# A change to a kernel

A Trainium2 kernel in Tile. Each change is traced through the code before it is run; then its result is given, and at the end why.

## The inputs

From the reference program:

~~~python
D_MODEL = 1024
BATCH = 1
SEQ = 1024
DEPTH = 1
NSA_HEADS = 8
NSA_KV_HEADS = 2
NSA_GROUP = NSA_HEADS // NSA_KV_HEADS
HEAD_DIM = 64
CMP_BLOCK = 32
CMP_STRIDE = 16
CMP_HIDDEN = 256
SEL_BLOCK = 64
SEL_TOPK = 8
WINDOW = 256
WIN_QBLOCK = 128
FORCE_SCORE = 1.0e4
RET_HEADS = 4
RET_QK_DIM = 64
RET_V_DIM = 128
RET_CHUNK = 128
D_FF = 4 * D_MODEL
ROPE_THETA = 10000.0
EPS = 1e-6
NEG_INF = -1.0e30
NSA_Q_DIM = NSA_HEADS * HEAD_DIM
NSA_KV_DIM = NSA_KV_HEADS * HEAD_DIM
NSA_GATE_DIM = 3 * NSA_HEADS
RET_QK_WIDTH = RET_HEADS * RET_QK_DIM
RET_V_WIDTH = RET_HEADS * RET_V_DIM
MIX_WIDTH = NSA_Q_DIM + RET_V_WIDTH
IN_SIZES = [NSA_Q_DIM, NSA_KV_DIM, NSA_KV_DIM, NSA_KV_DIM, NSA_KV_DIM, NSA_KV_DIM, NSA_KV_DIM,
            NSA_GATE_DIM, RET_QK_WIDTH, RET_QK_WIDTH, RET_V_WIDTH, RET_V_WIDTH]
IN_WIDTH = sum(IN_SIZES)
kernel_name = "hybrid_nsa_retention_sqrelu"
_drawn_inputs = setup_inputs
def setup_inputs(seed: int = 0) -> dict:
    key = jax.random.key(seed)
    ks = jax.random.split(key, 16)
    nrm = lambda k, shape, s: jax.random.normal(k, shape, jnp.float32) * s
    L = DEPTH
    return {
        "x": nrm(ks[0], (BATCH, SEQ, D_MODEL), 1.0),
        "ln1_w": 1.0 + nrm(ks[1], (L, D_MODEL), 0.02),
        "w_in": nrm(ks[2], (L, D_MODEL, IN_WIDTH), D_MODEL ** -0.5),
        "q_norm_w": 1.0 + nrm(ks[3], (L, HEAD_DIM), 0.02),
        "k_norm_w": 1.0 + nrm(ks[4], (L, 3, HEAD_DIM), 0.02),
        "cmp_pe_k": nrm(ks[5], (L, CMP_BLOCK, HEAD_DIM), 0.02),
        "cmp_pe_v": nrm(ks[6], (L, CMP_BLOCK, HEAD_DIM), 0.02),
        "cmp_wk1": nrm(ks[7], (L, CMP_BLOCK * HEAD_DIM, CMP_HIDDEN), (CMP_BLOCK * HEAD_DIM) ** -0.5),
        "cmp_wk2": nrm(ks[8], (L, CMP_HIDDEN, HEAD_DIM), CMP_HIDDEN ** -0.5),
        "cmp_wv1": nrm(ks[9], (L, CMP_BLOCK * HEAD_DIM, CMP_HIDDEN), (CMP_BLOCK * HEAD_DIM) ** -0.5),
        "cmp_wv2": nrm(ks[10], (L, CMP_HIDDEN, HEAD_DIM), CMP_HIDDEN ** -0.5),
        "ret_norm_w": 1.0 + nrm(ks[11], (L, RET_HEADS, RET_V_DIM), 0.02),
        "w_out": nrm(ks[12], (L, MIX_WIDTH, D_MODEL), MIX_WIDTH ** -0.5),
        "ln2_w": 1.0 + nrm(ks[13], (L, D_MODEL), 0.02),
        "w_up": nrm(ks[14], (L, D_MODEL, D_FF), D_MODEL ** -0.5),
        "w_down": nrm(ks[15], (L, D_FF, D_MODEL), D_FF ** -0.5),
    }
def setup_inputs(seed=0):
    import zlib
    import numpy as np
    out = dict(_drawn_inputs(seed))
    spreads = {}
    factors = {'ln1_w': 2.973,
     'q_norm_w': 8.0,
     'k_norm_w': 8.0,
     'cmp_pe_k': 26.662,
     'cmp_pe_v': 64.0,
     'ret_norm_w': 6.565,
     'ln2_w': 9.545}
    for name, (base, spread) in spreads.items():
        noise = np.random.default_rng([zlib.crc32(name.encode()), seed]).standard_normal(out[name].shape)
        drawn = base * np.exp(spread * noise) if base else spread * noise
        out[name] = __import__('jax').numpy.asarray(drawn.astype(out[name].dtype))
    for name, factor in factors.items():
        out[name] = (out[name] * factor).astype(out[name].dtype)
    return out
~~~

## The kernel

This version passes the check below. Parts that the changes do not touch are left out, as marked.

~~~python
import itertools
import math
from contextlib import ExitStack, nullcontext
import numpy as np
import concourse.bass as bass
import concourse.tile as tile
from concourse import mybir
from concourse._compat import with_exitstack
F32 = mybir.dt.float32
F32R = mybir.dt.float32r
I32 = mybir.dt.int32
AF = mybir.ActivationFunctionType
ALU = mybir.AluOpType
AX = mybir.AxisListType
PSUM = bass.MemoryType.PSUM
DRAM = bass.MemoryType.DRAM
S = 1024
D = 1024
NK = 8
NH = 8
NT = 8
FF = 4096
# ... lines 23 to 32 stand in the diff
RETW = 22
NVEC = 26
def weave(main, side, ratio):
    due = 0.0
    for _ in main:
        due += ratio
        while due >= 1.0:
            due -= 1.0
            if next(side, "end") == "end":
                due = -1e9
    for _ in side:
        pass
def blend(a, b, side, ratio):
    due = 0.0
    while True:
        x, y = next(a, "end"), next(b, "end")
        if x == "end" and y == "end":
            return
        due += ratio
        while due >= 1.0:
            due -= 1.0
            next(side, None)
def alternate(a, b):
    while True:
        x, y = next(a, "end"), next(b, "end")
        if x == "end" and y == "end":
            return
        yield
def staggered(gens):
    old = iter(())
    for g in gens:
        for step in g:
            yield
            if step == "tail":
                break
            next(old, None)
        yield from old
        old = g
    yield from old
def chain(*gens):
    for g in gens:
        yield from g
@with_exitstack
def hybrid_layer(ctx, tc, xT, x, wfm, wv, vecs, pe, w1, w2, w_out, w_up, w_down,
                 ident_d, bones_d, tabs, cmask_d, cau_d, win_d, tri_d, rowm_d, selc_d, out):
    nc = tc.nc
    dram = ctx.enter_context(tc.tile_pool(name="dram", bufs=1, space=DRAM))
    top = ctx.enter_context(tc.tile_pool(name="top", bufs=1))
    cst = ctx.enter_context(tc.tile_pool(name="cst", side="right", bufs=1))
    anchor = []
    def paced():
        return tc.issue_after(anchor[0]) if anchor else nullcontext()
    banks = ctx.enter_context(tc.tile_pool(name="banks", reuse_waits="tile", bufs=1, space=PSUM))
    class Ring:
        def widen(self):
            self.banks = itertools.cycle(BANKS["A2"] + BANKS["S2"][:2])
        def __init__(self, name):
            self.banks = itertools.cycle(BANKS[name])
        def tile(self, shape, dtype, name, tag=None):
            return banks.tile(shape, dtype, name=name, tag=f"bank{next(self.banks)}")
    def const(name, src, shape, pool):
        t = pool.tile(shape, F32, name=name)
        nc.gpsimd.dma_start(t, src)
        return t
    vec = top.tile([128, NVEC], F32, name="vec")
    nc.sync.dma_start(vec, vecs)
    ones = top.tile([128, 128], F32, name="ones")
    nc.vector.memset(ones, 1.0)
    dC = dram.tile([128, 2, 2, S + 64], F32R, name="dC")
    dK = dram.tile([128, 2, 2, S], F32R, name="dK")
    dQ = [dram.tile([128, 2, 2, S], F32R, name=f"dQ{g}") for g in range(2)]
    dRQ = dram.tile([128, 2, 2, S], F32R, name="dRQ")
    dRK = dram.tile([128, 2, 2, S], F32R, name="dRK")
# ... lines 106 to 111 stand in the diff
    nr1 = cst.tile([128, NT], F32, name="nr1")
    r1sq64 = cst.tile([128, NT], F32, name="r1sq64")
    gates = cst.tile([128, NT, 24], F32, name="gates")
    kcy = cst.tile([128, 2, 2, 64], F32R, name="kcy")
    vcs = [cst.tile([128, 2, 2, 64], F32R, name=f"vcs{g}") for g in range(2)]
    def head(d, h, part):
        return d[32 * h:32 * h + 32, part]
    def move(dst, src, q=None):
        return (q or nc.sync).dma_start(dst.bitcast(F32), src.bitcast(F32)).ins
    def fetch(tile, d, h, ts, swap=0):
        for part in range(2):
            at = 64 * (part ^ swap)
            move(tile[at:at + 64], head(d, h, part)[:, :, ts])
    def sub_lo(lo, src, hi, eng=nc.vector):
        eng.tensor_tensor(lo, src, hi.bitcast(F32), op=ALU.subtract)
    def rsqrt(pool, v, shape, tag):
        y = pool.tile(shape, F32, name=tag + "_y", tag=tag + "_y")
        a = pool.tile(shape, F32, name=tag + "_a", tag=tag + "_a")
        nc.vector.tensor_scalar(y.bitcast(I32), v.bitcast(I32), scalar1=-0.5, scalar2=1597463007.0,
                                op0=ALU.mult, op1=ALU.add)
        for n in range(3):
            nc.vector.tensor_tensor(a, y, y, op=ALU.mult)
            nc.vector.scalar_tensor_tensor(a, a, -0.5, v, op0=ALU.mult, op1=ALU.mult)
            nc.vector.scalar_tensor_tensor(v if n == 2 else y, a, 1.5, y, op0=ALU.add, op1=ALU.mult)
    st = ExitStack()
    xp = st.enter_context(tc.tile_pool(name="xp", reuse_waits="tile", bufs=1))
    wp = st.enter_context(tc.tile_pool(name="wp", reuse_waits="tile", bufs=WBUF))
    stage = ExitStack()
    sb = stage.enter_context(tc.tile_pool(name="sb", reuse_waits="tile", bufs=2))
    xhi = [xp.tile([128, S], F32R, name=f"xhi{k}") for k in range(NK)]
    xlo = [xp.tile([128, S], F32R, name=f"xlo{k}") for k in range(NK)]
    order = [("C", 0), ("C", 2), ("KW", 0), ("C", 1), ("C", 3), ("KW", 1), ("KW", 2), ("KW", 3)] + [
        (n, c) for n in ("V", "Q0", "Q1", "RQ", "RK", "RG0", "RVA", "RVB", "RG1") for c in range(4)]
    chunks = {}
    def ahead():
        if len(chunks) < len(order):
            key = order[len(chunks)]
            chunks[key] = load_chunk(*key)
    def load_chunk(name, c):
        shape = [128, 4, 128] if name in TAB else [128, 2, 280 if name == "V" else 256]
        n = shape[1] * shape[2]
        src = wv[c] if name == "V" else wfm[PIECES.index(name), c]
        raw = wp.tile([128, 560], F32, name=f"wr_{name}{c}", tag="wraw", bufs=RBUF)
        hi = wp.tile([128, 560], F32R, name=f"wh_{name}{c}", tag="whi")
        lo = wp.tile([128, 560], F32R, name=f"wl_{name}{c}", tag="wlo")
        nc.sync.dma_start(raw[:, :n], src)
        nc.scalar.copy(hi[:, :n], raw[:, :n])
        sub_lo(lo[:, :n], raw[:, :n], hi[:, :n], nc.vector if name in ("C", "KW") else nc.gpsimd)
        return [w[:, :n].rearrange("p (k c) -> p k c", k=shape[1]) for w in (hi, lo)]
    def prep_x(k):
        raw = xr.tile([128, S], F32, name=f"xraw{k}", tag="raw")
        for h in range(2):
            ts = slice(512 * h, 512 * h + 512)
            nc.sync.dma_start(raw[:, ts], xT[k][:, ts])
            nc.scalar.activation(xhi[k][:, ts], raw[:, ts], AF.Copy, scale=vec[:, k:k + 1])
            nc.vector.scalar_tensor_tensor(xlo[k][:, ts], raw[:, ts], vec[:, k:k + 1], xhi[k][:, ts].bitcast(F32),
                                           op0=ALU.mult, op1=ALU.subtract)
        return raw
    def add_squares(k, raw, acc):
        sq = acc if k == 0 else xr.tile([128, S], F32, name=f"xsq{k}", tag="xsq", bufs=2)
        nc.scalar.activation(sq, raw, AF.Square)
        if k:
            nc.vector.tensor_tensor(acc, acc, sq, op=ALU.add)
    def stats(acc):
        ssum = pms.tile([128, NT], F32, name="ssum", tag="pt")
        for t in range(NT):
            nc.tensor.matmul(ssum[:, t:t + 1], acc[:, 128 * t:128 * t + 128], ones[:, 0:1], start=True, stop=True)
        nc.vector.tensor_scalar(r1, ssum, scalar1=1.0 / D, scalar2=EPS, op0=ALU.mult, op1=ALU.add)
        rsqrt(cst, r1, [128, NT], "r1n")
        nc.vector.tensor_tensor(r1sq, r1, r1, op=ALU.mult)
        nc.vector.tensor_scalar(nr1, r1, scalar1=-1.0, scalar2=None, op0=ALU.mult)
        nc.vector.tensor_scalar(r1sq64, r1sq, scalar1=1.0 / 64, scalar2=None, op0=ALU.mult)
    def mm3(ps, name, t, k, half):
        wh, wl = (w[:, k % 4] for w in chunks[name, 2 * t + k // 4])
        ts = slice(half * 512, half * 512 + 512)
        nc.tensor.matmul(ps, wh, xhi[k][:, ts], start=k == 0, stop=False)
        nc.tensor.matmul(ps, wh, xlo[k][:, ts], start=False, stop=False)
        nc.tensor.matmul(ps, wl, xhi[k][:, ts], start=False, stop=k == NK - 1)
# ... lines 190 to 196 left out
    def drain_rope(name, half, pA, pB):
        t0 = half * 4
        ts = slice(half * 512, half * 512 + 512)
# ... lines 200 to 202 left out
        t2 = sb.tile([128, 512], F32, name=f"t2_{name}{half}", tag="t2", bufs=1)
        t3 = sb.tile([128, 512], F32, name=f"t3_{name}{half}", tag="t3")
        t4 = sb.tile([128, 512], F32, name=f"t4_{name}{half}", tag="t4", bufs=1)
        if name in WCOL:
            raw = sb.tile([128, 2, 512], F32, name=f"raw_{name}{half}", tag="raw")
            sq = sb.tile([128, 2, 512], F32, name=f"sq_{name}{half}", tag="sq", bufs=1)
            for j, p in ((0, pA), (1, pB)):
                nc.scalar.copy(raw[:, j], p)
                nc.scalar.activation(sq[:, j], p, AF.Square)
            ss = pms.tile([128, 4, 4], F32, name=f"ss_{name}{half}", tag="pt")
            nc.gpsimd.tensor_tensor(sq[:, 0], sq[:, 0], sq[:, 1], op=ALU.add)
            for t in range(4):
                nc.tensor.matmul(ss[:, t], sq[:, 0, t * 128:(t + 1) * 128], bones, start=True, stop=True)
            s = sb.tile([128, 4, 4], F32, name=f"s_{name}{half}", tag="s")
            nc.vector.tensor_tensor(s, ss, r1sq64[:, t0:t0 + 4, None].broadcast_to([128, 4, 4]),
                                    op=ALU.mult)
            nc.vector.tensor_scalar(s, s, scalar1=EPS, scalar2=None, op0=ALU.add)
            rsqrt(sb, s, [128, 4, 4], "sn")
            nc.vector.scalar_tensor_tensor(
                s, s, -0.125 if name[0] == "Q" else 1.0,
                r1[:, t0:t0 + 4, None].broadcast_to([128, 4, 4]), op0=ALU.mult, op1=ALU.mult)
# ... lines 224 to 231 left out
            wa, wb = vec[:, WCOL[name]:WCOL[name] + 1], vec[:, WCOL[name] + 1:WCOL[name] + 2]
            a, b = raw[:, 0], raw[:, 1]
            nc.vector.tensor_tensor(a, a, bc, op=ALU.mult)
            nc.vector.tensor_tensor(b, b, bc, op=ALU.mult)
            for o, u, w, tb in ((t1, a, wa, cos), (t2, b, wb, sin), (t3, b, wb, cos), (t4, a, wa, sin)):
                nc.vector.scalar_tensor_tensor(o, u, w, tb, op0=ALU.mult, op1=ALU.mult)
        else:
            for o, u, tb in ((t1, pA, cos), (t4, pA, sin), (t2, pB, sin), (t3, pB, cos)):
                nc.vector.tensor_tensor(o, u, tb, op=ALU.mult)
        nc.vector.tensor_tensor(t1, t1, t2, op=ALU.subtract)
        nc.vector.tensor_tensor(t3, t3, t4, op=ALU.add)
        dst = {"C": dC, "KW": dK, "Q0": dQ[0], "Q1": dQ[1], "RQ": dRQ, "RK": dRK}[name]
        for j, o in ((0, t1), (1, t3)):
            stg = sb.tile([128, 2, 512], F32R, name=f"stg_{name}{half}{j}", tag="stg", bufs=SB)
            nc.scalar.copy(stg[:, 0], o)
            sub_lo(stg[:, 1], o, stg[:, 0])
            move(dst[:, :, j, ts], stg, nc.gpsimd)
    def fm_piece(name, pp=None):
        load_tables(name)
        pp = pp or {}
        for t in range(2):
            for h in range(2):
                if (t, h) in pp:
                    continue
                p = pp[t, h] = pacc.tile([128, 512], F32, name=f"a_{name}{t}{h}", tag="acc")
                for k in range(NK):
# ... lines 258 to 260 left out
                    if k % 2:
                        yield
                if t:
                    drain_rope(name, h, pp[0, h], p)
                    yield
    def tm_piece(name):
        n = 280 if name == "V" else 256
        for t in range(NT):
            p = pacc.tile([128, 512], F32, name=f"a_{name}{t}", tag="acc")
            tk = slice(t * 128, t * 128 + 128)
            for k in range(NK):
                wh, wl = (c[:, k % 2, :n] for c in chunks[name, k // 2])
                with paced():
                    nc.tensor.matmul(p[:, :n], xhi[k][:, tk], wh, start=k == 0, stop=False)
                    nc.tensor.matmul(p[:, :n], xhi[k][:, tk], wl, start=False, stop=False)
                    nc.tensor.matmul(p[:, :n], xlo[k][:, tk], wh, start=False, stop=k == NK - 1)
                if k % 2 and t == 7:
                    ahead()
                if k % 2:
                    yield
# ... lines 281 to 307 left out
    def compress():
# ... lines 309 to 314 left out
        for j in range(2):
            for kv in range(2):
                dst, src = [w[:, kv, :, j] for w in (w2h, w2l)], w2r[:, kv]
                if kv == 0:
                    dst = [w.rearrange("p f (i j) -> p f i j", j=2) for w in dst]
                    src = src.rearrange("p f (j i) -> p f i j", j=2)
                nc.scalar.copy(dst[0], src)
                sub_lo(dst[1], src, dst[0])
        for kv in range(2):
            ext = cp.tile([128, 2, 2, S + 64], F32R, name=f"ext{kv}", tag="ext", bufs=1)
            for g in range(2):
                for hl in range(2):
                    src = head(dC, 2 * kv + g, hl)
# ... lines 328 to 330 left out
            for hf in range(2):
                ps = pcp.tile([128, 2, 2, 66], F32, name=f"cps{kv}{hf}", tag="pt")
                for i in range(16):
                    if i % 4 == 0:
                        raw = cp.tile([128, 4, 128], F32, name=f"w1r{kv}{hf}{i}", tag="w1r", bufs=3)
# ... lines 336 to 339 left out
                        wh = cp.tile([128, 4, 128], F32R, name=f"w1h{kv}{hf}{i}", tag="w1h", bufs=3)
                        wl = cp.tile([128, 4, 128], F32R, name=f"w1l{kv}{hf}{i}", tag="w1l", bufs=3)
# ... lines 342 to 348 left out
                lo = cp.tile([128, 2, 66], F32, name=f"clo{kv}{hf}", tag="clo")
# ... lines 350 to 383 left out
    def retention(h, hf):
        half = slice(512 * hf, 512 * hf + 512)
# ... lines 386 to 402 left out
        for i in range(2):
# ... lines 404 to 429 left out
            for e in range(2):
                if c:
                    nc.tensor.matmul(yc[:, e], rq[:, t0 + 128 * e:t0 + 128 * e + 128], sh, start=True, stop=False)
                for kt in range(e + 1):
                    cs = slice(256, 384) if kt else slice(128 * e, 128 * e + 128)
# ... lines 435 to 468 left out
        for _ in range(2):
# ... lines 470 to 480 left out
    with ExitStack() as s1:
        pacc = Ring("A1")
        pcp = Ring("C1")
        pms = Ring("M1")
        first = [("C", 0, 0), ("C", 1, 0), ("KW", 0, 0), ("C", 0, 1), ("C", 1, 1), ("KW", 0, 1)][:5]
        ps = {f: pacc.tile([128, 512], F32, name="a_%s%d%d" % f, tag="acc") for f in first}
        with tc.tile_pool(name="xr", side="right", reuse_waits="tile", bufs=XBUF) as xr:
            acc = xr.tile([128, S], F32, name="xacc", bufs=1)
            for k in range(NK):
                for _ in range({0: 1, 2: 3, 4: 2}.get(k, 0)):
                    ahead()
                raw = prep_x(k)
# ... lines 493 to 516 left out
        with tc.tile_pool(name="cp", reuse_waits="tile", bufs=2) as cp:
# ... lines 518 to 520 left out
        ak = late.enter_context(tc.tile_pool(name="ak", side="right", reuse_waits="tile", bufs=3))
        ae = late.enter_context(tc.tile_pool(name="ae", side="right", reuse_waits="tile", bufs=1))
        def load_k(g, half):
            out = []
            ts = slice(512 * half, 512 * half + 512)
# ... lines 526 to 547 left out
        for half in range(2):
            keys[0, half] = load_k(0, half)
        qs = {0: load_q(0, 3)}
        for half in range(2):
# ... lines 552 to 560 left out
    def attention(other):
# ... lines 562 to 613 left out
        def scores(g, J, r, q, res):
            h = 4 * g + r
            ks, kw = ([keys.get((g, half), (None, None))[br] for half in range(2)] for br in range(2))
            sm = ap.tile([128, 3, 2, 2], F32, name=f"rs{J}{h}", tag="rs", bufs=4)
            mn = ap.tile([128, 2, 3], F32, name=f"mn{J}{h}", tag="mn", bufs=4)
            for u in range(2):
# ... lines 620 to 624 left out
                for col in range(0, n, 512):
# ... lines 626 to 628 left out
                    if n <= 512:
                        parts = [(0, n, cau[:, 512 - n:512], False)]
                    else:
                        m = w if col + w < n else w - 128
                        blocks = biases[g, J][:, u, col // 64:(col + m) // 64]
                        parts = [(0, m, blocks, True)] if m else []
                        if m < w:
                            parts.append((m, 128, cau[:, 384:512], False))
                    for o, m, msk, rep in parts:
                        src, dst = ps[:, o:o + m], buf[:, col + o:col + o + m]
                        if rep:
                            msk = msk[:, :, None].broadcast_to([128, m // 64, 64])
                            src = src.rearrange("p (j k) -> p j k", k=64)
                            dst = dst.rearrange("p (j k) -> p j k", k=64)
                        nc.vector.tensor_tensor_reduce(
                            out=dst, in0=src, in1=msk, scale=1.0,
                            scalar=3.0e38 if step == 0 else mn[:, u, (step - 1) % 2:(step - 1) % 2 + 1],
                            op0=ALU.add, op1=ALU.min, accum_out=mn[:, u, step % 2:step % 2 + 1])
                        step += 1
                    yield
                fin = (step - 1) % 2
                nc.scalar.activation(buf[:, :n], buf[:, :n], AF.Exp, scale=-1.0,
# ... lines 651 to 654 left out
                nc.vector.tensor_tensor_reduce(
                    out=buf[:, 1024:1024 + m], in0=ps[:, :m], in1=winm[:, 384 - m:384], scale=1.0,
                    scalar=3.0e38, op0=ALU.add, op1=ALU.min, accum_out=mn[:, u, 2:3])
                nc.scalar.activation(buf[:, 1024:1024 + m], buf[:, 1024:1024 + m], AF.Exp, scale=-1.0,
                                     bias=mn[:, u, 2:3], accum_out=sm[:, 0, u, 1:2])
                res.append((buf, n, m))
                yield
            nc.vector.reciprocal(sm[:, 1], sm[:, 0])
            nc.vector.tensor_tensor(sm[:, 2], sm[:, 1], gates[:, 2 * J:2 * J + 2, 8 + h:24:8], op=ALU.mult)
            for u, (buf, n, m) in enumerate(res):
                nc.gpsimd.tensor_scalar(buf[:, :n], buf[:, :n], scalar1=sm[:, 2, u, 0:1], scalar2=1.0,
                                        op0=ALU.mult, op1=ALU.mult)
                nc.gpsimd.tensor_scalar(buf[:, 1024:1024 + m], buf[:, 1024:1024 + m],
                                        scalar1=sm[:, 2, u, 1:2], scalar2=1.0, op0=ALU.mult, op1=ALU.mult)
            yield
        def split_T(pt, w, nm):
            th = ap.tile([128, 512], F32R, name=f"th{nm}", tag="th", bufs=TBUF)
            tl = ap.tile([128, 512], F32R, name=f"tl{nm}", tag="tl", bufs=TBUF)
            nc.scalar.copy(th[:, :w], pt[:, :w])
            sub_lo(tl[:, :w], pt[:, :w], th[:, :w])
            return th, tl
        def cmp_T(g, J, rp_):
# ... lines 677 to 682 left out
            nc.scalar.copy(ch, pt[:, :256])
            sub_lo(cl, pt[:, :256], ch)
            return ch, cl
        box = {}
        def values(g, J, r, res):
# ... lines 688 to 691 left out
            for kt in range(2 * J + 2):
                us = [u for u in range(2) if kt <= 2 * J + u]
                work.append((kt, 0, us, [128 * kt] * len(us)))
            for kt in range(max(0, 2 * J - 2), 2 * J + 2):
                us = [u for u in range(2) if max(0, 2 * J + u - 2) <= kt <= 2 * J + u]
                work.append((kt, 1, us, [1024 + 128 * (kt - max(0, 2 * J + u - 2)) for u in us]))
            banks = [[]]
            used = 0
            for item in work:
                if used + 128 * len(item[2]) > 512:
                    banks.append([])
                    used = 0
                banks[-1].append((used, item))
# ... lines 705 to 707 left out
            def product():
                bank, parts, last = todo.pop(0)
                for n, (o, (kt, br, us, cols)) in enumerate(bank):
                    cs = slice(128 * us[0], 128 * us[-1] + 128)
                    end = last and n == len(bank) - 1
                    for q in parts:
                        mm = nc.tensor.matmul(po[:, cs], vals[g, kt // 4][:, kt % 4, br], q[:, o:o + 128 * len(us)],
                                              start=False, stop=end and q is parts[1])
                anchor[:] = [mm.ins]
            for i, bank in enumerate(banks):
                pt = ppt.tile([128, 512], F32, name=f"pt{J}{h}{i}", tag="pt")
                for o, (kt, br, us, cols) in bank:
                    for u, c in zip(us, cols):
                        nc.tensor.transpose(pt[:, o:o + 128], res[u][0][:, c:c + 128], ident)
                        o += 128
                todo.append((bank, split_T(pt, o, f"{J}{h}{i}"), i == len(banks) - 1))
# ... lines 724 to 726 left out
                elif len(todo) > 3:
                    product()
                yield
            while todo:
                product()
                yield
            finish(J, h, po)
            yield
        def finish(J, h, po):
            hp, e = divmod(h, 2)
            if e == 0:
                box["m"] = ap.tile([128, 256], F32, name=f"mh{J}{hp}", tag="mh", bufs=1)
                box["t"] = ap.tile([128, 256], F32, name=f"mt{J}{hp}", tag="mt", bufs=1)
            mh, tmp = box["m"], box["t"]
            sl = slice(64 * e, 64 * e + 64)
            nc.scalar.copy(tmp[sl], po[64:128])
            nc.vector.tensor_tensor(mh[sl], po[0:64], tmp[sl], op=ALU.add)
            if e:
                m2 = ap.tile([128, 2, 256], F32R, name=f"m2{J}{hp}", tag="m2", bufs=1)
                nc.scalar.copy(m2[:, 0], mh)
                sub_lo(m2[:, 1], mh, m2[:, 0], nc.gpsimd)
                move(dMix[hp][:, :, 256 * J:256 * J + 256], m2, nc.gpsimd)
                stored.add((hp, J))
        before = [iter(())] * 2
        for _ in compressed(0, 3, qs[0]):
            next(other, None)
        for i, (g, J) in enumerate(order_gj):
# ... lines 754 to 760 left out
            for r in range(4):
                res = []
                now = scores(g, J, r, qs[i], res)
                if r in (1, 2):
                    now = chain(now, itertools.islice(nxt, 4 if r == 1 else 9))
                blend(before.pop(0), now, other, RATE[i])
                before.append(values(g, J, r, res))
# ... lines 768 to 770 left out
        pacc.widen()
        for _ in other:
            pass
    stored, mixa, mixr, wo, hac, r2, totals = set(), {}, {}, {}, [], [], {}
    mxs = ExitStack()
    def load_wout(o, part, eng):
        raw = op.tile([128, 4, 128], F32, name=f"wor{o}{part}", tag="wor", bufs=WOR)
        nc.sync.dma_start(raw, w_out[o][:, 4 * part:4 * part + 4])
        wh = op.tile([128, 4, 128], F32R, name=f"woh{o}{part}", tag=f"woh{o}")
        wl = op.tile([128, 4, 128], F32R, name=f"wol{o}{part}", tag=f"wol{o}")
        nc.scalar.copy(wh, raw)
        sub_lo(wl, raw, wh, eng)
        wo[o, part] = wh, wl
    def load_mix(pool, hf):
        for k in range(4):
            m = mixa[k, hf] = pool.tile([128, 2, 512], F32R, name=f"mixa{k}{hf}", tag=f"m{k}")
            move(m, dMix[k][:, :, 512 * hf:512 * hf + 512])
    def product(p, o, part, mix, hf, ks=range(4)):
        wh, wl = wo[o, part]
        for k in ks:
            mh, ml = mix[k, hf][:, 0], mix[k, hf][:, 1]
            with paced():
                nc.tensor.matmul(p, wh[:, k], mh, start=k == ks[0], stop=False)
                nc.tensor.matmul(p, wh[:, k], ml, start=False, stop=False)
                nc.tensor.matmul(p, wl[:, k], mh, start=False, stop=k == ks[-1])
            yield
    def rows_a(hf):
        ts = slice(512 * hf, 512 * hf + 512)
        load_mix(mb if hf else ma, hf)
        for o in range(NK):
            p = pacc.tile([128, 512], F32, name=f"oa{o}{hf}", tag="acc")
            yield from product(p, o, 0, mixa, hf)
            nc.vector.tensor_tensor(hac[o][:, ts], p, hac[o][:, ts], op=ALU.add)
            yield
# ... lines 805 to 841 stand in the diff
        psc = Ring("S2")
        ppt = Ring("T2")
        pov = Ring("O2")
        attention(chain(*(piece(n) for n in ("RVA", "RVB", "RG1")), early()))
    late.close()
    mb = mxs.enter_context(tc.tile_pool(name="mb", reuse_waits="tile", bufs=1))
    with ExitStack() as s1:
        rp = s1.enter_context(tc.tile_pool(name="rp", side="right", reuse_waits="tile", bufs=RT))
        psc = Ring("S3")
        pacc = Ring("A3")
# ... lines 852 to 948 stand in the diff
    f = np.float32
    t = np.arange(S)
    inv = (10000.0 ** (-np.arange(32, dtype=np.float64) / 32)).astype(f)
    ang = t.astype(f)[:, None] * inv[None, :]
    cos, sin = np.cos(ang).T, np.sin(ang).T
    tabs = np.empty((4, 128, 2, S), f)
    tabs[1, :, 0], tabs[1, :, 1] = np.tile(cos, (4, 1)), np.tile(sin, (4, 1))
    tabs[0, :64] = tabs[1, :64]
    tabs[0, 64:, 0], tabs[0, 64:, 1] = 1.0, 0.0
    for h in range(4):
        lg = math.log(1.0 - 2.0 ** (-5.0 - h))
        gq, gk = np.exp(lg * (t + 1)), np.exp(-lg * (t + 1)) * 64 ** -0.5
        r = slice(32 * h, 32 * h + 32)
        tabs[2, r, 0], tabs[2, r, 1] = cos * gq, sin * gq
        tabs[3, r, 0], tabs[3, r, 1] = cos * gk, sin * gk
    tabs = tabs.reshape(4, 128, 2, 2, 512).transpose(0, 3, 1, 2, 4)
    bones = np.kron(np.eye(4), np.ones((32, 1)))
    p = np.arange(128)
    tok = (128 * np.arange(8)[None, :] + p[:, None])
    c = np.arange(64)
    cmask = np.where((16 * (c - 56) + 31)[None] <= p[:, None], 0.0, BIG)
    caus = np.where(p[None, :] <= p[:, None], 0.0, BIG)
    cau = np.concatenate([np.zeros((128, 384)), caus], 1)
    win = np.concatenate([np.where(p[None, :] > p[:, None], 0.0, BIG), np.zeros((128, 128)), caus], 1)
    tri = (p[:, None] <= p[None, :])
# ... lines 974 to 979 left out
    add = np.where(forced, 1e4, np.where(valid, 0.0, -1.0))
    selc = np.stack([mul, add], 2)
# ... lines 982 to 984 left out
def _layout(x, ln1_w, w_in, q_norm_w, k_norm_w, cmp_pe_k, cmp_pe_v, cmp_wk1, cmp_wk2, cmp_wv1, cmp_wv2,
            ret_norm_w, w_out, ln2_w, w_up, w_down):
# ... lines 987 to 989 left out
    lo, hi = np.arange(32), np.arange(32, 64)
    def pair(starts):
        return np.concatenate([s + lo for s in starts] + [s + hi for s in starts])
# ... lines 993 to 1004 left out
    one = np.ones(64, xs.dtype)
    qn, kn = a(q_norm_w)[0], a(k_norm_w)[0]
    vecs = [a(ln1_w)[0].reshape(8, 128).T, a(ln2_w)[0].reshape(8, 128).T]
    for heads in ([kn[0], kn[0], one, one], [kn[1], kn[1], kn[2], kn[2]], [qn] * 4):
        vecs.append(np.concatenate([h[:32] for h in heads])[:, None])
        vecs.append(np.concatenate([h[32:] for h in heads])[:, None])
    vecs.append(a(ret_norm_w)[0].T)
# ... lines 1012 to 1015 left out
    arrs = dict(
        xT=xs.T.reshape(8, 128, S), x=xs.reshape(8, 128, D), wfm=wfm, wv=wv,
        vecs=np.concatenate(vecs, 1), pe=np.tile(np.stack([a(cmp_pe_k)[0].T, a(cmp_pe_v)[0].T]), (1, 1, 2)),
        w1=w1, w2=w2, w_out=tiles(a(w_out)[0]), w_up=tiles(a(w_up)[0]),
        w_down=a(w_down)[0].reshape(32, 128, D))
    return {k: np.ascontiguousarray(v) for k, v in arrs.items()}
def kernel(**inputs):
# ... lines 1023 to 1027 left out
    for n in _NAMES:
        feed[f"in_{n}"] = arrs[n]
        args.append(nc.dram_tensor(f"in_{n}", arrs[n].shape, mybir.dt.from_np(arrs[n].dtype),
                                   kind="ExternalInput").ap())
    args.append(nc.dram_tensor("out_0", (8, 128, S), F32, kind="ExternalOutput").ap())
# ... lines 1033 to 1036 left out
    return np.ascontiguousarray(o.reshape(D, S).T)[None]
~~~

## The check

Each version is built for the chip and then run in the instruction-level simulator with its race detector on. The run must end, and the outputs must be finite and agree with the reference within bounds. A version can fail by a data race, a semaphore race, a deadlock, NaN or inf, wrong values, a read of memory that it has not written, or a refusal by the build. The simulator fills memory that was never written with NaN and refuses most reads of bytes that still belong to an earlier tile. Tile gives a tile its slot at its first write; tiles of one tag take their slots in the order in which the code first writes them, while other ready work may be reordered; a deadlock over slots is found when the kernel is built.

## Change 1, to the kernel above

~~~diff
--- before.py
+++ after.py
@@ -23,10 +23,10 @@
 EPS = 1e-6
 BIG = 1.0e30
 WBUF, RBUF, XBUF, VBUF, PBUF, TBUF = 6, 2, 6, 2, 5, 4
-SB, WOR, RL, RT, FR = 3, 2, 5, 3, 3
+SB, WOR, RL, RT = 3, 2, 5, 3
 CR, RR, RR2, RATE = 0.5, 0.7, 1.0, [0.85, 0.6, 0.45, 0.4, 0.5, 0.6, 0.55, 0.4, 1.0]
 BANKS = {"A1": [0, 1, 2, 3, 4], "M1": [5, 6], "C1": [7], "S2": [5, 6, 7], "T2": [0, 1, 2], "O2": [3], "A2": [4],
-         "S3": [5, 6], "M3": [0, 1, 2], "A3": [4, 7, 3], "A4": [4, 7, 3, 5, 6, 2], "R4": [0, 1], "U5": [0, 1, 2, 3], "D5": [4, 5, 6, 7]}
+         "S3": [5, 6], "M3": [0, 1, 2], "A3": [4, 7, 3], "A4": [4, 7, 3, 5, 6, 2], "R4": [0, 1], "UX": [0, 1, 2], "UY": [3, 4, 7], "UZ": [5, 6], "D8": [0, 1, 2, 3, 4, 5, 6, 7]}
 PIECES = ["C", "KW", "Q0", "Q1", "RQ", "RK", "RVA", "RVB", "RG0", "RG1"]
 TAB = {"C": 0, "KW": 1, "Q0": 1, "Q1": 1, "RQ": 2, "RK": 3}
 WCOL = {"C": 16, "KW": 18, "Q0": 20, "Q1": 20}
@@ -106,6 +106,8 @@
     dRV = [dram.tile([NT, 128, 2, 2, 128], F32R, name=f"dRV{j}") for j in range(2)]
     dRG = [dram.tile([NT, 128, 2, 128], F32, name=f"dRG{j}") for j in range(2)]
     dV = dram.tile([NT, 128, 4, 2, 64], F32R, name="dV")
+    dH = [dram.tile([128, S], F32, name=f"dH{o}") for o in range(NK)]
+    dU = [dram.tile([128, S], F32, name=f"dU{f}") for f in range(32)]
     dMix = [dram.tile([128, 2, S], F32R, name=f"dMix{j}") for j in range(4)]
     r1 = cst.tile([128, NT], F32, name="r1")
     r1sq = cst.tile([128, NT], F32, name="r1sq")
@@ -805,37 +807,31 @@
             if hf:
                 load_wout(o, 1, nc.gpsimd)
             yield
-    def rows_r(hf, ks=range(4), then=None):
+    def rows_r(hf, ks=range(4), then=None, order=range(NK)):
         ts = slice(512 * hf, 512 * hf + 512)
-        for o in range(NK):
+        for o in order:
             p = pacc.tile([128, 512], F32, name=f"ob{o}{hf}{ks[0]}", tag="acc")
             yield from product(p, o, 1, mixr, hf, ks)
             nc.vector.tensor_tensor(hac[o][:, ts], p, hac[o][:, ts], op=ALU.add)
             if then:
                 then(o, hf)
             yield
-    def squares(pool, o, hf):
-        h = hac[o][:, 512 * hf:512 * hf + 512]
-        sq = r2[hf] if o == 0 else pool.tile([128, 512], F32, name=f"osq{o}{hf}", tag="osq", bufs=2)
-        nc.scalar.activation(sq, h, AF.Square)
-        if o:
-            nc.vector.tensor_tensor(r2[hf], r2[hf], sq, op=ALU.add)
     def early():
-        nonlocal op, ma
+        nonlocal op, ma, hs
         st.close()
         hs = ctx.enter_context(tc.tile_pool(name="hs", reuse_waits="tile", bufs=1))
         r2.extend(hs.tile([128, 512], F32, name=f"r2{hf}") for hf in range(2))
+        ma = ctx.enter_context(tc.tile_pool(name="ma", reuse_waits="tile", bufs=1))
         op = mxs.enter_context(tc.tile_pool(name="op", reuse_waits="tile", bufs=1))
-        ma = mxs.enter_context(tc.tile_pool(name="ma", reuse_waits="tile", bufs=1))
         for o in range(NK):
-            hac.append(hs.tile([128, S], F32, name=f"hac{o}"))
+            hac.append(hs.tile([128, S], F32, name=f"hac{o}", tag=f"hac{o}"))
             nc.sync.dma_start(hac[o], xT[o])
             load_wout(o, 0, nc.gpsimd)
             yield
         while not all((k, J) in stored for k in range(4) for J in range(2)):
             yield
         yield from rows_a(0)
-    op = ma = mb = None
+    op = ma = mb = hs = None
     with ExitStack() as s1:
         ap = s1.enter_context(tc.tile_pool(name="at", side="right", reuse_waits="tile", bufs=2))
         pacc = Ring("A2")
@@ -852,97 +848,235 @@
         pms = Ring("M3")
         weave(staggered(retention(h, 0) for h in range(4)), rows_a(1), RR)
         weave(staggered(retention(h, 1) for h in range(4)), chain(rows_r(0), rows_r(1, range(1))), RR2)
-    hp_ = ctx.enter_context(tc.tile_pool(name="hp", side="right", reuse_waits="tile", bufs=1))
-    hhi = [hp_.tile([128, S], F32R, name=f"hhi{k}") for k in range(NK)]
-    hlo = [hp_.tile([128, S], F32R, name=f"hlo{k}") for k in range(NK)]
-    fw = ctx.enter_context(tc.tile_pool(name="fw", side="right", reuse_waits="tile", bufs=2))
-    def split_w(pool, src, nm, bufs):
-        raw = fw.tile([128, 1024], F32, name=f"fr_{nm}", tag="fraw", bufs=FR)
-        nc.sync.dma_start(raw, src)
-        hi = pool.tile([128, 1024], F32R, name=f"fh_{nm}", tag="fh" + nm[0], bufs=bufs)
-        lo = pool.tile([128, 1024], F32R, name=f"fl_{nm}", tag="fl" + nm[0], bufs=bufs)
-        nc.scalar.copy(hi, raw)
-        sub_lo(lo, raw, hi)
-        return hi, lo
-    wu = {}
+    NU, NG, CH = 16, 8, 4
+    ups = ExitStack()
+    hp_ = ups.enter_context(tc.tile_pool(name="hp", side="right", reuse_waits="tile", bufs=1))
+    fw = ups.enter_context(tc.tile_pool(name="fw", side="right", reuse_waits="tile", bufs=1))
+    hhi = {n: [hp_.tile([128, 512], F32R, name=f"bh{n}{m}") for m in range(4)] for n in ("11", "21", "T2")}
+    hlo = {"T2": [hp_.tile([128, 512], F32R, name=f"blT2{m}") for m in range(4)]}
+    mas = [ma.tile([128, 2, 512], F32R, name=f"bl{k}", tag=f"m{k}") for k in range(4)]
+    for i, n in enumerate(("11", "21")):
+        hlo[n] = [t[:, i] for t in mas]
+    def split(to, raw):
+        nc.scalar.copy(to[0], raw)
+        sub_lo(to[1], raw, to[0])
+    def minus(out, a, b, op=ALU.subtract):
+        nc.vector.tensor_tensor(out, a, b, op=op)
+    def quarter(half, m, hf):
+        return hac[4 * half + m][:, 512 * hf:512 * hf + 512]
+    def small(nm):
+        return fw.tile([128, 512], F32, name=nm, tag="w" + nm[0], bufs=4)
+    def scaled(o, hf):
+        ts = slice(512 * hf, 512 * hf + 512)
+        nc.gpsimd.dma_start(dH[o][:, ts], hac[o][:, ts])
+        nc.scalar.activation(hac[o][:, ts], hac[o][:, ts], AF.Copy, scale=vec[:, 8 + o:9 + o])
+    def part(n, m):
+        return hhi[n][m], hlo[n][m]
+    def early_sums(m):
+        t2 = op.tile([128, 512], F32, name=f"t2{m}", tag="t2", bufs=2)
+        minus(quarter(0, m, 0), quarter(0, m, 1), quarter(0, m, 0))
+        minus(t2, quarter(1, m, 1), quarter(0, m, 0))
+        split(part("T2", m), t2)
+        minus(quarter(1, m, 0), quarter(1, m, 0), t2)
+    def late_sums():
+        for m in range(4):
+            split(part("T1", m), quarter(0, m, 0))
+        yield
+        for m in range(4):
+            minus(quarter(0, m, 1), quarter(1, m, 1), quarter(0, m, 1))
+            split(part("T3", m), quarter(0, m, 1))
+        yield
+        for m in range(4):
+            split(part("22", m), quarter(1, m, 1))
+        yield
+        for m in range(4):
+            split(part("T4", m), quarter(1, m, 0))
+        yield
+    slots = itertools.chain([8, 9, 10, 11, 8, 9, 10, 11], itertools.cycle(range(12)))
+    def operand(p, n):
+        i = next(slots)
+        pool, tag = (hs, f"hac{i}") if i < 8 else (fw, f"wo{i}")
+        t = pool.tile([128, 2, 512], F32R, name=f"w{n}_{p}", tag=tag)
+        return t[:, 0], t[:, 1]
+    wu, wr = {}, {}
+    def fetch_up(p):
+        if p < NU:
+            wr[p] = [small(f"raw{p}{i}") for i in range(4)]
+            for i, t in enumerate(wr[p]):
+                nc.sync.dma_start(t, w_up[2 * p + i // 2][:, 4 * (i % 2):4 * (i % 2) + 4].rearrange("p k c -> p (k c)"))
+    def first_up(p):
+        wu[p] = {}
+        for i, n in enumerate(("11", "12")):
+            wu[p][n] = operand(p, n)
+            split(wu[p][n], wr[p][i])
+    def sums_up(p):
+        a1, a2, b1, b2 = wr[p]
+        s1, s2, s3, s4 = (small(f"s{p}{i}") for i in range(4))
+        minus(s1, b1, b2, ALU.add)
+        minus(s2, s1, a1)
+        minus(s3, a1, b1)
+        minus(s4, a2, s2)
+        wr[p] = s2, s1, s3, s4, b2
+    def rest_up(p):
+        for n, t in zip(("S2", "S1", "S3", "S4", "22"), wr.pop(p)):
+            wu[p][n] = operand(p, n)
+            split(wu[p][n], t)
+            yield
+    px, py_, pz = Ring("UX"), Ring("UY"), Ring("UZ")
+    def up(p):
+        w = wu[p]
+        def product(ps, wn, hn, first):
+            wh, wl = w[wn]
+            for m in range(4):
+                cs = slice(128 * m, 128 * m + 128)
+                bh, bl = part(hn, m)
+                nc.tensor.matmul(ps, wh[:, cs], bh, start=first and m == 0, stop=False, skip_group_check=not first)
+                nc.tensor.matmul(ps, wh[:, cs], bl, start=False, stop=False, skip_group_check=not first)
+                nc.tensor.matmul(ps, wl[:, cs], bh, start=False, stop=m == 3, skip_group_check=not first)
+        def temp(nm):
+            return fp.tile([128, 512], F32, name=f"{nm}{p}", tag="tmp", bufs=6)
+        def relu2(src, i, hf):
+            u = temp(f"u{i}{hf}")
+            nc.scalar.activation(u, src, AF.Relu)
+            nc.scalar.activation(u, u, AF.Square)
+            nc.gpsimd.dma_start(dU[2 * p + i][:, 512 * hf:512 * hf + 512], u)
+        x = px.tile([128, 512], F32, name=f"px{p}")
+        z = pz.tile([128, 512], F32, name=f"pz{p}")
+        product(x, "11", "11", True)
+        s1 = temp("s1")
+        nc.scalar.copy(s1, x)
+        product(z, "12", "21", True)
+        nc.vector.tensor_tensor(s1, z, s1, op=ALU.add)
+        relu2(s1, 0, 0)
+        yield
+        y = py_.tile([128, 512], F32, name=f"py{p}")
+        product(x, "S2", "T2", False)
+        s2 = temp("s2")
+        nc.scalar.copy(s2, x)
+        product(y, "S1", "T1", True)
+        s5 = temp("s5")
+        nc.scalar.copy(s5, y)
+        yield
+        product(x, "S3", "T3", False)
+        nc.vector.tensor_tensor(s5, x, s5, op=ALU.add)
+        relu2(s5, 1, 1)
+        product(y, "S4", "22", False)
+        nc.vector.tensor_tensor(s2, y, s2, op=ALU.add)
+        relu2(s2, 0, 1)
+        yield
+        product(x, "22", "T4", False)
+        relu2(x, 1, 0)
+        yield
+    fetch_up(0)
+    for o in range(NK):
+        scaled(o, 0)
+        split(part("21" if o >= 4 else "11", o % 4), quarter(o // 4, o % 4, 0))
+    first_up(0)
+    sums_up(0)
+    pacc = Ring("A4")
+    def ready(o, hf):
+        scaled(o, 1)
+        if o >= 4:
+            early_sums(o - 4)
+    for _ in rows_r(1, range(1, 4), ready, (0, 4, 1, 5, 2, 6, 3, 7)):
+        pass
+    mxs.close()
+    fp = ctx.enter_context(tc.tile_pool(name="fp", reuse_waits="tile", bufs=2))
+    hq = ups.enter_context(tc.tile_pool(name="hq", side="right", reuse_waits="tile", bufs=1))
+    for n in ("T1", "T3", "22", "T4"):
+        hhi[n] = [hq.tile([128, 512], F32R, name=f"bh{n}{m}") for m in range(4)]
+        hlo[n] = [hq.tile([128, 512], F32R, name=f"bl{n}{m}") for m in range(4)]
+    v2 = {}
+    def scale(hf):
+        for o in range(NK):
+            h = fp.tile([128, 512], F32, name=f"hs{o}{hf}", tag="tmp", bufs=6)
+            nc.sync.dma_start(h, dH[o][:, 512 * hf:512 * hf + 512])
+            if o == 0:
+                nc.scalar.activation(r2[hf], h, AF.Square)
+            else:
+                nc.scalar.activation(h, h, AF.Square)
+                nc.vector.tensor_tensor(r2[hf], r2[hf], h, op=ALU.add)
+        ps = pz.tile([128, 512], F32, name=f"pr{hf}")
+        nc.tensor.matmul(ps, ones, r2[hf], start=True, stop=True)
+        v2[hf] = fp.tile([128, 512], F32, name=f"rv2{hf}", bufs=1)
+        nc.vector.tensor_scalar(v2[hf], ps, scalar1=1.0 / D, scalar2=EPS, op0=ALU.mult, op1=ALU.add)
+        nc.vector.reciprocal(r2[hf], v2[hf])
+    fetch_up(1)
+    first_up(1)
+    first = [up(0), up(1)]
+    for u in first:
+        next(u)
+    for _ in alternate(rest_up(0), late_sums()):
+        pass
+    sums_up(1)
+    for _ in rest_up(1):
+        pass
+    fetch_up(2)
+    for _ in first[0]:
+        pass
+    first_up(2)
+    for _ in first[1]:
+        pass
+    for p in range(2, NU):
+        sums_up(p)
+        for _ in rest_up(p):
+            pass
+        if p + 1 < NU:
+            fetch_up(p + 1)
+            first_up(p + 1)
+        for _ in up(p):
+            pass
+        if p in (6, 8):
+            scale(p // 2 - 3)
+    ups.close()
     with ExitStack() as s1:
-        pacc = Ring("A4")
-        def parts(o, hf):
+        fd = s1.enter_context(tc.tile_pool(name="fd", reuse_waits="tile", bufs=1))
+        pd = Ring("D8")
+        places = [[(fd, f"d{g}{i}") for i in range(12 + 4 * g)] + [(ma, f"m{k}") for k in range(4 - 4 * g)] for g in range(2)]
+        def load_down(g):
+            ops = []
+            for n, f in enumerate(range(CH * g, CH * g + CH)):
+                for i, (nm, src) in enumerate((("u", dU[f]), ("w", w_down[f]))):
+                    raw = fd.tile([128, S], F32, name=f"d{nm}r{f}", tag="raw", bufs=4)
+                    nc.sync.dma_start(raw, src)
+                    to = []
+                    for j in range(2):
+                        pool, tag = places[(g + 1) % 2][4 * n + 2 * i + j]
+                        to.append(pool.tile([128, S], F32R, name=f"d{nm}{j}{f}", tag=tag))
+                    split(to, raw)
+                    ops.append(to)
+            return ops[0::2], ops[1::2]
+        def down(ps, o, hf, us, ws, i):
+            cs, ts = slice(128 * o, 128 * o + 128), slice(512 * hf, 512 * hf + 512)
+            (uh, ul), (wh, wl) = us[i], ws[i]
+            nc.tensor.matmul(ps, wh[:, cs], uh[:, ts], start=i == 0, stop=False)
+            nc.tensor.matmul(ps, wl[:, cs], uh[:, ts], start=False, stop=False)
+            nc.tensor.matmul(ps, wh[:, cs], ul[:, ts], start=False, stop=i == CH - 1)
+        def add(ps, g, o, hf):
             ts = slice(512 * hf, 512 * hf + 512)
-            h = hac[o][:, ts]
-            nc.scalar.activation(hhi[o][:, ts], h, AF.Copy, scale=vec[:, 8 + o:9 + o])
-            nc.vector.scalar_tensor_tensor(hlo[o][:, ts], h, vec[:, 8 + o:9 + o],
-                                           hhi[o][:, ts].bitcast(F32), op0=ALU.mult, op1=ALU.subtract)
-        for f in range(2):
-            wu[f] = split_w(fw, w_up[f].rearrange("p k c -> p (k c)"), f"u{f}", 2)
+            y = ys[o][:, ts]
+            if g == 0:
+                nc.vector.tensor_tensor(y, y, v2[hf], op=ALU.mult)
+            nc.vector.tensor_tensor(y, ps, y, op=ALU.add)
+            if g == NG - 1:
+                (nc.vector if o == NK - 1 else nc.gpsimd).tensor_tensor(y, y, r2[hf], op=ALU.mult)
+                nc.sync.dma_start(out[o][:, ts], y)
+        ops = {0: load_down(0)}
+        ys = [hs.tile([128, S], F32, name=f"y{o}", tag=f"hac{o}") for o in range(NK)]
         for o in range(NK):
-            parts(o, 0)
-        for _ in rows_r(1, range(1, 4), parts):
-            pass
-    mxs.close()
-    NC_, CH = 16, 2
-    with ExitStack() as st:
-        fp = st.enter_context(tc.tile_pool(name="fp", reuse_waits="tile", bufs=2))
-        pu = Ring("U5")
-        pd = Ring("D5")
-        def load_up(f):
-            if f < 2 * NC_:
-                wu[f] = split_w(fw, w_up[f].rearrange("p k c -> p (k c)"), f"u{f}", 2)
-        def up(f):
-            wh, wl = wu.pop(f)
-            uh = fp.tile([128, S], F32R, name=f"uh{f}", tag="uh", bufs=4)
-            ul = fp.tile([128, S], F32R, name=f"ul{f}", tag="ul", bufs=4)
-            for hf in range(2):
-                ts = slice(512 * hf, 512 * hf + 512)
-                ps = pu.tile([128, 512], F32, name=f"pu{f}{hf}", tag="u")
-                for k in range(NK):
-                    cs = slice(128 * k, 128 * k + 128)
-                    nc.tensor.matmul(ps, wh[:, cs], hhi[k][:, ts], start=k == 0, stop=False)
-                    nc.tensor.matmul(ps, wh[:, cs], hlo[k][:, ts], start=False, stop=False)
-                    nc.tensor.matmul(ps, wl[:, cs], hhi[k][:, ts], start=False, stop=k == NK - 1)
-                u = fp.tile([128, 512], F32, name=f"u{f}{hf}", tag="u", bufs=3)
-                nc.scalar.activation(u, ps, AF.Relu)
-                nc.scalar.activation(u, u, AF.Square)
-                nc.scalar.copy(uh[:, ts], u)
-                sub_lo(ul[:, ts], u, uh[:, ts])
-            load_up(f + 2)
-            return uh, ul
-        def down(c, us, ws):
-            for o in range(NK):
-                cs = slice(128 * o, 128 * o + 128)
-                for hf in range(2):
-                    ts = slice(512 * hf, 512 * hf + 512)
-                    ps = pd.tile([128, 512], F32, name=f"pd{c}{o}{hf}", tag="d")
-                    for i in range(CH):
-                        (uh, ul), (wh, wl) = us[i], ws[i]
-                        nc.tensor.matmul(ps, wh[:, cs], uh[:, ts], start=i == 0, stop=False)
-                        nc.tensor.matmul(ps, wl[:, cs], uh[:, ts], start=False, stop=False)
-                        nc.tensor.matmul(ps, wh[:, cs], ul[:, ts], start=False, stop=i == CH - 1)
-                    y = hac[o][:, ts]
-                    if c == 0:
-                        nc.vector.tensor_tensor(y, y, v2[hf], op=ALU.mult)
-                    nc.vector.tensor_tensor(y, ps, y, op=ALU.add)
-                    if c == 1 and o == NK - 1:
-                        nc.vector.reciprocal(r2[hf], v2[hf])
-                    if c == NC_ - 1:
-                        (nc.vector if o == NK - 1 else nc.gpsimd).tensor_tensor(y, y, r2[hf], op=ALU.mult)
-                        nc.sync.dma_start(out[o][:, ts], y)
-        def scale(hf):
-            for o in range(NK):
-                squares(fp, o, hf)
-            ps = pd.tile([128, 512], F32, name=f"pr{hf}", tag="d")
-            nc.tensor.matmul(ps, ones, r2[hf], start=True, stop=True)
-            v2[hf] = fp.tile([128, 512], F32, name=f"rv2{hf}", bufs=1)
-            nc.vector.tensor_scalar(v2[hf], ps, scalar1=1.0 / D, scalar2=EPS, op0=ALU.mult, op1=ALU.add)
-        us, v2 = {}, {}
-        for c in range(NC_):
-            for f in range(2 * c, 2 * c + 3):
-                if f < 2 * NC_ and f not in us:
-                    us[f] = up(f)
-                    if f < 2:
-                        scale(f)
-            ws = [split_w(fp, w_down[f], f"d{f}", 3) for f in (2 * c, 2 * c + 1)]
-            down(c, [us[2 * c], us[2 * c + 1]], ws)
+            nc.sync.dma_start(ys[o], dH[o])
+        for g in range(NG):
+            if g < NG - 1:
+                ops[g + 1] = load_down(g + 1)
+            us, ws = ops.pop(g)
+            units = list(itertools.product(range(NK), range(2)))
+            for some in ([units[:8], units[8:]] if g == 0 else [[u] for u in units]):
+                ps = {u: pd.tile([128, 512], F32, name=f"pd{g}{u[0]}{u[1]}") for u in some}
+                for i in range(CH):
+                    for u in some:
+                        down(ps[u], *u, us, ws, i)
+                for u in some:
+                    add(ps[u], g, *u)
 _NAMES = ["xT", "x", "wfm", "wv", "vecs", "pe", "w1", "w2", "w_out", "w_up", "w_down",
           "ident", "bones", "tabs", "cmask", "cau", "winm", "tri", "rowm", "selc"]
 def _constants():
~~~

### Trace

**1. Hunks, in diff order.**
- Constants: `FR` goes. Rings `U5`/`D5` give way to `UX` [0,1,2], `UY` [3,4,7], `UZ` [5,6] and `D8` [0..7].
- DRAM: adds `dH[8]` and `dU[32]`, each [128,1024] F32.
- `rows_r` takes an `order`; `squares` goes. `hs` becomes nonlocal, `ma` moves below `op` into `ctx`, and `hac{o}` gets explicit tags.
- Up projection: rewritten with seven products per pair of row tiles, slots `hac0..7` and `wo8..11`, raw tags `wr`/`ws`, and results in `dU`.
- Down projection: eight groups of four, pool `fd`, tags `d0*`/`d1*` plus `m0..3`, and accumulators `ys` in `hac{o}`.

**2. Algebra.** Let A11, A12 be the K halves of `w_up[2p]`, A21, A22 those of `w_up[2p+1]`, and Bij = `quarter(i-1, m, j-1)`.
- `sums_up` gives S1=A21+A22, S2=S1−A11, S3=A11−A21, S4=A12−S2.
- `early_sums` gives T1=B12−B11 in quarter(0,m,0), T2=B22−T1, and B21−T2 in quarter(1,m,0), called "T4".
- x = A11B11, then +S2T2, +S3T3, +A22(B21−T2). z = A12B21. y = S1T1, then +S4B22.
- Outputs: x+z gives C11. Snapshot `s2` (A11B11+S2T2) plus y gives C12. Third-stage x plus S1T1 gives C22. Final x gives C21.
- Expanding C21 cancels to A21B11+A22B21. `relu2` indices (0,0), (1,1), (0,1), (1,0) match. No sign is wrong.

**3. Are the B quarters overwritten too early?** `split(part("21" if o >= 4 else "11", ...), quarter(...,0))` runs for all o before `rows_r(1, ...)`. The order (0,4,1,5,...) scales row m before row 4+m, and only then runs `early_sums(m)`. `late_sums` takes T1 from quarter(0,m,0), computes T3 as B22−B12 in quarter(0,m,1), then splits B22 and T4. Each source is intact at its read.

**4. Unscaled residual.** `scaled` issues `dma_start(dH[o][:, ts], hac[o][:, ts])` before multiplying `hac` in place, and Tile tracks that write-after-read. Both halves are stored: hf 0 in the first loop and hf 1 in `ready`. `scale` and `ys` therefore read fully written, unscaled rows.

**5. Operand slots.** The sequence is 8,9,10,11,8,9,10,11 and then 0..11 cyclically.
- p=0 first: 8,9. p=1 first: 10,11. Both first phases of `up` are emitted before `rest_up(0)` takes 8,9,10,11,0.
- Slot 0 is tag `hac0`, still an activation. `alternate` runs S2/T1, S1/T3, S3/22, S4/T4 and then operand 22, so the last reads of `hac[0]` precede it.
- `rest_up(1)` takes 1..5 and `first_up(2)` 6,7, after `late_sums`. p=2 rest: 8..11,0. p=3 first: 1,2, while p=2 holds 6..11,0, so 9 are live of 12.
- `rest_up(3)` takes 3..7 after `up(2)`, the last reader of 6,7. The same 7+2 pattern holds through p=15.

**6. Does `wr` (four buffers) deadlock?** `fetch_up(1)` wants four slots, but raw03 (b2) is read until the last split of `rest_up(0)`, emitted later. Only raw13 waits. `first_up(1)` needs raw10 and raw11. `rest_up(0)` needs `hac0`, which depends on `late_sums` and not on raw13. `sums_up(1)`, the first reader of raw13, follows. A wait exists, but no cycle. Four `ws` tiles are freed by each `rest_up` before the next `sums_up` needs them.

**7. PSUM.** x, y and z each own a whole bank, and nothing else opens a group in it. After the first product the bits stay set, since in this kernel only a `first_mm` matmul clears them, and `start=False` then adds, as the Trainium skill's PSUM page states. `skip_group_check=not first` covers the reopened group. The reads `nc.scalar.copy(s1, x)` and `nc.scalar.copy(s2, x)`, between products, are ordered against later matmuls by bank tracking. Each vector add has one PSUM input. `D8` with `units[:8]` opens eight groups in eight banks, and the next eight wait for `add`, emitted first.

**8. `tmp`, six buffers.** An `up` writes s1,u,s2,s5,u,u,u. With two first phases emitted, only s1 and u of each precede. s2 and s5 are the only long holders, and both die within the same `up`. `scale` takes short-lived `h` tiles between calls. No shortage arises.

**9. Pool nesting.** Left: top, hs, ma, op, mb. `mxs.close()` removes mb and op; fp, then fd, go on top. Right: cst, then hp, fw, hq, these three closed together by `ups.close()` before fd opens. All are last-in, first-out. Had `ma` stayed above `op` in `ctx`, this would break, but it is entered before `op`.

**10. Space.** Old peak with visible tags: hs 36, op 36, ma 16, mb at least 16, hp 64, fw 28 = 196 KiB plus constants.
- New, before `mxs.close()`: 36+16+40+16+32+32 = 172.
- New up phase: hs 36, ma 16, fp 12+4, hp 32, fw 8+8+16, hq 64 = 196.
- Down phase: 36+16+16 + fd (28×4 + 16 = 128) = 196.

The constants are common to all, and the old total passed. In bytes, each new peak is 200704 plus the constants, not above the old one.

**11. Mix tags.** `mas` reuses `m{k}` in `ma`. Where `mixr` tiles live is left out. If the half-1 tiles were there, `mas` would wait on matmuls of `rows_r(1, ...)`, which need nothing from `mas`.

**12. Down phase.** `places[1]` has 16 fd tags for even g, `places[0]` 12 fd tags plus `m0..3` for odd g. Index 4n+2i+j reaches 15. Group g+1 uses the opposite set from g; g+2 reuses g's after its matmuls are emitted. `m{k}` is released by the last `up`. `ops[0::2]` are u, `ops[1::2]` w. `ys` takes `hac{o}` after the last operands.

**13. Normalisation.** `scale` runs at p=6 and p=8, giving hf 0 and 1. It leaves `v2` as mean plus EPS and `r2` as its reciprocal. `add` multiplies by `v2` at g=0 and by `r2` at g=7, for the same value as before. `v2` sits in fp, which stays open.

**14. Names.** `temp("s1")` at p=1 and `small` both form "s11" in different pools. Slots go by pool and tag; the Trainium skill does not say whether names must differ. Rounding: a few extra float32 adds around hi/lo products add only small error.

**15. Weighing.** No certain fault appears. The riskiest access is operand `22` of p=0 overwriting `hac0`, closed by the `alternate(rest_up(0), late_sums())` order. Remaining doubt lies in builder checks and unseen constants. The forecast is a pass.

Verdict before the run: it passes the check (chance of passing: 86 in 100).

### Result

The version passed the check. It also gave the right result on a Trainium2 chip.

## Why change 1 passed

A near version deadlocked:

~~~text
DeadlockException: Deadlock detected!
Tile s00_8716 (needed by I-8720, InstTensorTensor from kernel.py::864) is waiting for a slot of tag 'wt' of pool 'fw' (bufs=8); all of that tag's slots are held by wr00_8422, wr01_8423, wr02_8424, wr03_8425, wr10_8636, wr11_8637, wr12_8638, wr13_8639.
If the tiles on a line above must be live at the same time, raise bufs= for their tag or give some of them another tag.
  line 1156, in kernel: with tile.TileContext(nc, schedule_with_timeline_sim=True) as tc:
~~~

From that version to this one (the hunks that bear on the fault; 2 others are left out):

~~~diff
--- before.py
+++ after.py
@@ -866,5 +866,5 @@
         return hac[4 * half + m][:, 512 * hf:512 * hf + 512]
     def small(nm):
-        return fw.tile([128, 512], F32, name=nm, tag="wt", bufs=8)
+        return fw.tile([128, 512], F32, name=nm, tag="w" + nm[0], bufs=4)
     def scaled(o, hf):
         ts = slice(512 * hf, 512 * hf + 512)
@@ -882,11 +882,15 @@
         for m in range(4):
             split(part("T1", m), quarter(0, m, 0))
+        yield
         for m in range(4):
             minus(quarter(0, m, 1), quarter(1, m, 1), quarter(0, m, 1))
             split(part("T3", m), quarter(0, m, 1))
+        yield
         for m in range(4):
             split(part("22", m), quarter(1, m, 1))
+        yield
         for m in range(4):
             split(part("T4", m), quarter(1, m, 0))
+        yield
     slots = itertools.chain([8, 9, 10, 11, 8, 9, 10, 11], itertools.cycle(range(12)))
     def operand(p, n):
@@ -898,5 +902,5 @@
     def fetch_up(p):
         if p < NU:
-            wr[p] = [small(f"wr{p}{i}") for i in range(4)]
+            wr[p] = [small(f"raw{p}{i}") for i in range(4)]
             for i, t in enumerate(wr[p]):
                 nc.sync.dma_start(t, w_up[2 * p + i // 2][:, 4 * (i % 2):4 * (i % 2) + 4].rearrange("p k c -> p (k c)"))
@@ -906,6 +910,6 @@
             wu[p][n] = operand(p, n)
             split(wu[p][n], wr[p][i])
-    def rest_up(p):
-        a1, a2, b1, b2 = wr.pop(p)
+    def sums_up(p):
+        a1, a2, b1, b2 = wr[p]
         s1, s2, s3, s4 = (small(f"s{p}{i}") for i in range(4))
         minus(s1, b1, b2, ALU.add)
@@ -913,7 +917,10 @@
         minus(s3, a1, b1)
         minus(s4, a2, s2)
-        for n, t in (("S2", s2), ("S1", s1), ("S3", s3), ("S4", s4), ("22", b2)):
+        wr[p] = s2, s1, s3, s4, b2
+    def rest_up(p):
+        for n, t in zip(("S2", "S1", "S3", "S4", "22"), wr.pop(p)):
             wu[p][n] = operand(p, n)
             split(wu[p][n], t)
+            yield
     px, py_, pz = Ring("UX"), Ring("UY"), Ring("UZ")
     def up(p):
@@ -966,4 +973,5 @@
         split(part("21" if o >= 4 else "11", o % 4), quarter(o // 4, o % 4, 0))
     first_up(0)
+    sums_up(0)
     pacc = Ring("A4")
     def ready(o, hf):
@@ -999,19 +1007,22 @@
     for u in first:
         next(u)
-    rest_up(0)
-    late_sums()
-    rest_up(1)
+    for _ in alternate(rest_up(0), late_sums()):
+        pass
+    sums_up(1)
+    for _ in rest_up(1):
+        pass
     fetch_up(2)
     for _ in first[0]:
         pass
     first_up(2)
-    fetch_up(3)
     for _ in first[1]:
         pass
     for p in range(2, NU):
-        rest_up(p)
+        sums_up(p)
+        for _ in rest_up(p):
+            pass
         if p + 1 < NU:
+            fetch_up(p + 1)
             first_up(p + 1)
-        fetch_up(p + 2)
         for _ in up(p):
             pass
~~~

The tightest place is the raw weight slots around the first two row-tile pairs. `sums_up(0)` runs before `fetch_up(1)`, and `small` now uses `tag="w" + nm[0], bufs=4`, so `raw..` and `s..` tiles never compete. By then `first_up(0)` and `sums_up(0)` have made the last reads of raw00, raw01 and raw02. raw03 is kept for the `22` split at the end of `rest_up(0)`, so only raw13 waits, and nothing in `rest_up(0)` needs raw13.

In the near version one tag `wt` with eight slots held both kinds. The message lists wr00 to wr03 and wr10 to wr13 as the holders and s00 as the waiter. Every wr0 tile still had a read in `rest_up(0)` that comes with or after s00, and every wr1 tile had reads in `rest_up(1)`, so no slot could free. That tiles of one tag are first written in code order is given with the check; that a slot is held until its tile's last read fits the holders that the message names.

A second ordering also changed. `alternate(rest_up(0), late_sums())` puts all `late_sums` reads ahead of operand `22` in `hac0`. The near version wrote that operand first. Nothing in `late_sums` needs that operand, and ready work may be reordered, so the printed code shows a wait there but no cycle; the message does not mention it.

The trace in hindsight. The forecast was right. Step 6 decided it: it follows raw03 and raw13 and finds a wait without a cycle. It leaves out that `sums_up(0)` before `fetch_up(1)` and the separate `ws` slots are what make this so; step 15 ranks the `hac0` order first, which is a different place and not the one in the message.

Step 10 is false in "Old peak with visible tags: ... = 196 KiB". The old last phase held hs 36, hp 64, fw 28 and fp 70 (uh 16, ul 16, u 6, osq 4, down weights 24, rv2 4), which is 198 KiB. The new 196 stays below it, so the conclusion stands.

Step 11 rested on left-out lines. The result settles the doubts on `mixr` placement, repeated names and builder checks.

To carry over. When a change prefetches a second set of tiles before the first is consumed, list for each tag the tiles whose last read comes after the next first write of that tag; if they fill `bufs`, the new tile waits, as raw13 does here. The build deadlocks if each of those tiles still has a read that cannot run without the waiting tile, as with s00; temporaries computed from those tiles can then be given more `bufs`, their own tag or an earlier place, or the prefetch can be issued later.
